# A change to a kernel

A Trainium2 kernel in raw Bass. Each change is traced through the code before it is run; then its result is given, and at the end why.

## The inputs

From the reference program:

~~~python
D_MODEL = 1024
BATCH = 1
SEQ = 256
DEPTH = 1
M_HEADS = 4
M_HEAD_DIM = D_MODEL // (2 * M_HEADS)
M_CHUNK = 64
CONV_W = 4
A_HEADS = 8
A_KV_GROUPS = 2
A_HPG = A_HEADS // A_KV_GROUPS
A_HEAD_DIM = D_MODEL // (2 * A_HEADS)
CMP_BLOCK = 32
CMP_STRIDE = 16
SEL_BLOCK = 64
SEL_TOP_N = 16
WINDOW = 512
Q_BLOCK = 128
FORCED_BONUS = 1e3
NUM_BUCKETS = 32
MAX_DISTANCE = 128
N_EXPERTS = 32
TOP_K = 4
D_EXPERT = D_MODEL
SWIGLU_LIMIT = 7.0
SWIGLU_ALPHA = 1.702
EXPERT_ROWS = 128
EPS = 1e-6
D_MIX = M_HEADS * M_HEAD_DIM + A_HEADS * A_HEAD_DIM
SPLIT_SIZES = (
    M_HEADS * M_HEAD_DIM,
    M_HEADS * M_HEAD_DIM,
    M_HEADS * M_HEAD_DIM,
    M_HEADS * M_HEAD_DIM,
    M_HEADS,
    M_HEADS,
    A_HEADS * A_HEAD_DIM,
    A_KV_GROUPS * A_HEAD_DIM,
    A_KV_GROUPS * A_HEAD_DIM,
    A_KV_GROUPS * A_HEAD_DIM,
    A_KV_GROUPS * A_HEAD_DIM,
    A_KV_GROUPS * A_HEAD_DIM,
    A_KV_GROUPS * A_HEAD_DIM,
    A_HEADS * 3,
)
D_IN = sum(SPLIT_SIZES)
DEPTH_2 = 2
def setup_inputs(seed=0):
    out = dict(first_inputs(seed))
    for name, value in second_inputs(seed + 1).items():
        if name != "x":
            out[name + "_2"] = value
    return out
def setup_inputs(seed=0):
    import zlib
    import numpy as np
    out = dict(_drawn_inputs(seed))
    spreads = {}
    factors = {'g_post_ffn': 3.16,
     'pos_cmp_k': 8.0,
     'b_router': 3.717,
     'b_up': 8.0,
     'b_down': 8.0,
     'q_norm_g_2': 8.0,
     'k_norm_g_2': 7.055,
     'lambda_q1_2': 3.279,
     'subln_g_2': 4.251,
     'b_rg_2': 8.0,
     'b_ig_2': 8.0,
     'rec_norm_g_2': 3.858,
     'norm_ffn_g_2': 3.72}
    for name, (base, spread) in spreads.items():
        noise = np.random.default_rng([zlib.crc32(name.encode()), seed]).standard_normal(out[name].shape)
        drawn = base * np.exp(spread * noise) if base else spread * noise
        out[name] = __import__('jax').numpy.asarray(drawn.astype(out[name].dtype))
    for name, factor in factors.items():
        out[name] = (out[name] * factor).astype(out[name].dtype)
    return out
~~~

## The kernel

This version passes the check below. Parts that the changes do not touch are left out, as marked.

~~~python
import math
from contextlib import ExitStack
import numpy as np
import concourse.bass as bass
from concourse import mybir
F32 = mybir.dt.float32
I32 = mybir.dt.int32
ALU = mybir.AluOpType
ACT = mybir.ActivationFunctionType
AX_X = mybir.AxisListType.X
P = 128
D = 1024
CHUNKS = D // P
S = 256
# ... lines 15 to 20 left out
AH, AG, AD = 8, 2, 64
CMP_BLOCK, CMP_STRIDE = 32, 16
# ... lines 23 to 43 left out
SLOTS, SLOT = 13, 2048
DOUBLE = 2 * SLOT
ANTE, ANTE_AT = 3, 12 * SLOT
EXPERT_DOUBLES = 6
EARLY_SLOTS = 8
# ... lines 49 to 54 left out
    at, out = 0, {}
# ... lines 56 to 66 left out
def constants():
    at, width = const_at()
# ... lines 69 to 87 left out
    cos, sin = np.ones((P, 3, HD2), np.float32), np.zeros((P, 3, ROPE), np.float32)
# ... lines 89 to 107 left out
    out, at = {}, 0
    for name, n in rows.items():
        out[name] = base + at
        at += n
    return out, at
def spread(ap, n):
    return ap.unsqueeze(1).broadcast_to([ap.shape[0], n, ap.shape[1]])
def spread_last(ap, n):
    return ap.unsqueeze(len(ap.shape)).broadcast_to(list(ap.shape) + [n])
class Steps:
    def __init__(self, eng, sem, base=0):
        self.eng, self.sem, self.base, self.n = eng, sem, base, 0
    def __call__(self, ins):
        self.n += 1
# ... lines 122 to 128 stand in the diff
            order.append(("ada", 4 + PAIR_AFTER.index(j)))
    return order + [("w_out", 0), ("ada", 10), ("ada", 11)] + [("w_out", j) for j in range(1, 4)]
def early_places():
    out, at = {}, 0
    for kind, j in EARLY:
        wide = 2 if kind == "ada" else 1
        out[kind, j] = (at, wide)
        at += wide
        assert at % wide == 0
    return out
PAIR_AFTER = (1, 3, 5, 7, 9, 11)
EARLY = early_order()
EARLY_AT = early_places()
W_IN_COLS = [0, 256, 512, 768, C_KC, C_QA, C_QA + 256, C_KS, C_KW, 1024, 1280, 1536, 1792]
def filled_before(slot):
    return sum(1 for n, _ in EARLY_AT.values() if n % EARLY_SLOTS == slot)
SEMS = """consts_in params_in x_in bias_rows_in small_in xr_in
params_turned params_ready x_turned residual_ready trel_made trel_out trel_copied bias_read
bias_turned bias_ready
rstd_ready c_sig side_parts gate_in c_silu ada_made ada_cols params2_read ada_rest_made mod_ready h_ready x1_rows
z_made z_out conv_ready conv_sig qk_ready kcv_ready cmp_made cmp_out const_ready
# ... lines 150 to 152 left out
p_turned pt_ready pv_made ya_ready y_made yg_turned yg_made y_root x1_cols
gain_moved tail_gains sides_made y_squared yg_cols
var_ready y_var n2_var x1_turned n2_summed x1_squared h2_rows routed logits_ready logit_exp_in logit_exp gates_ready
placed listed list_turned table_ready biases_in gates_turned gates_t steps_v steps_a ada_used cmp_w_in rows_copied c_in c_turned params2_in params2_turned lam_in lam_exp lam_read lam_made lru_log""".split()
PASS_SEMS = """sel_ready hot_ready pg_ready bias_used u_free sig_ready act_ready gathered x_rows
scattered x_copied x_turned pg_turned pg_rows act_turned act_t y_rows acc_done steps clamped""".split()
AGAIN = {
    "m_sq": ("params_turned", 1), "m_summed": ("params_ready", 1), "m_root": ("x_turned", 1), "m_y": ("trel_made", 1),
    "m_x": ("residual_ready", 1), "n_sq": ("trel_copied", 1), "n_summed": ("c_in", 32),
    "n_root": ("gate_in", 48), "n_h": ("bias_turned", 1), "xr_made": ("z_made", 15), "xr_out": ("z_out", 15),
    "gt_made": ("bias_ready", 1), "gt_out": ("side_parts", 1), "rows_made": ("params2_turned", 1), "rows_sq": ("var_ready", 1),
    "rows_summed": ("rstd_ready", 2), "rows_root": ("c_sig", 1), "rows_free": ("c_silu", 1), "roped": ("ada_made", 1),
# ... lines 165 to 174 left out
    "f_root": ("y_made", 4), "f_h": ("yg_turned", 4), "gu_made": ("yg_made", 5), "g_sig": ("y_root", 2),
# ... lines 176 to 179 left out
def build(nc, x, c, w_ada, b_ada, g_pre_mix, g_post_mix, g_pre_ffn, g_post_ffn, w_in, b_gates, conv_qk,
          w_cmp_k, w_cmp_v, pos_cmp_k, pos_cmp_v, rel_bias, w_out, w_router, b_router, w_up, b_up,
# ... lines 182 to 192 left out
    with ExitStack() as ctx:
        def sb(name, shape, dt=F32, stack=ctx):
            return stack.enter_context(nc.sbuf_tensor(name, shape, dt))
# ... lines 196 to 198 left out
        slot_in = [ctx.enter_context(nc.semaphore(f"slot_in{i}")) for i in range(SLOTS)]
        pb = [ctx.enter_context(nc.psum_tensor(f"bank{i}", [P, 512], F32)) for i in range(8)]
        mem = sb("ring_and_columns", [P, SLOTS * SLOT + 3 * CHUNKS * T2])
        ring = mem[:, 0:SLOTS * SLOT].rearrange("p (a n) -> p a n", n=SLOT)
        column_tile = lambda i: mem[:, SLOTS * SLOT + CHUNKS * T2 * i:SLOTS * SLOT + CHUNKS * T2 * (i + 1)].rearrange("p (k n) -> p k n", k=CHUNKS)
# ... lines 204 to 214 left out
        ones = sb("ones", [P, P])
# ... lines 216 to 220 left out
        mod = sb("modulation", [P, 48])
# ... lines 222 to 236 left out
        sc = sb("silu_c", [P, CHUNKS])
        one = ExitStack()
        b1 = lambda name, shape, dt=F32: sb(name, shape, dt, one)
        PR1 = b1("param_rows1", [n1, P])
        PR2 = b1("param_rows2", [n2, P])
        POSR = b1("pos_rows", [64, P])
        xin = yT[:].rearrange("p k n -> p (k n)")[:, 0:TT * D].rearrange("p (t d) -> p t d", t=TT)
        rbx = b1("rel_bias_sb", [BUCKETS + 1, AH])
        BG = b1("gate_bias", [MH, 2])
        wga = b1("w_gate_rows", [P, CHUNKS, 32])
        GI = b1("gate_columns", [P, TT, 8])
        XS = b1("row_scale", [P, 3, TT])
        spare = ring[:, EARLY_SLOTS:SLOTS, :].rearrange("p a n -> p (a n)")
        spare_at = [0]
        def in_spare(n):
            a = spare_at[0]
            spare_at[0] += n
            assert spare_at[0] <= (SLOTS - EARLY_SLOTS) * SLOT
            return spare[:, a:a + n]
        PAIRS_L = CMP_STRIDE // 2
        WC = in_spare(CMP_BLOCK * AD).rearrange("p (m kv e) -> p m kv e", kv=2, e=AD)
        ZC = in_spare(8 * (3 + S)).rearrange("p (k n) -> p k n", k=8)
        SG = in_spare(4 * S).rearrange("p (a k n) -> p a k n", a=2, k=2)
        KCV = in_spare(2 * S).rearrange("p (k n) -> p k n", k=2)
        KPF = in_spare(4 * S + PAIRS_L)
        KR = in_spare(AD)[0:AD, :]
        KP = KPF[:, 0:4 * S].rearrange("p (a g k j m) -> p a g k j m", k=2, a=2, g=AG, m=PAIRS_L)
        in_spare((SLOTS - EARLY_SLOTS - 1) * SLOT - spare_at[0])
        MR = in_spare(2 * 512).rearrange("p (a n) -> p a n", a=2)
# ... lines 266 to 272 stand in the diff
        MM = b1("max_rows", [MH, 2, S])
        aC = b1("a_cols", [P, 4 * MH])
        GA = b1("branch_gates", [P, TT, 24])
        CV = b1("conv_out", [P, 8, S])
        GB = CV
        gain_rows = CV[:, 0:4, :].rearrange("p k n -> p (k n)")
        QT = b1("q_nsa", [P, 4, S])
        KD = b1("k_nsa", [P, 4, S])
        VS = b1("v_nsa", [P, 2, TT, P])
        VM = b1("v_mlstm", [P, TT, MH * (MD + 1)])
        VMH = VM[:].rearrange("p t (h n) -> p t h n", h=MH)
        metain = VM[0:META, :, :].rearrange("p t n -> p (t n)")[:, 0:D]
        SO = b1("sig_o", [P, 4, S])
        KC = b1("k_cmp", [P, 2, NCMP])
        VC = b1("v_cmp", [NCMP, 2, AD])
        idle_h = hT[:].rearrange("p k n -> p (k n)")
        idle_s = sq[:].rearrange("p k n -> p (k n)")
        DE = b1("decay", [P, 2, 384])
# ... lines 291 to 304 left out
        NM = b1("neg_max", [P, 16, 2])
        SM = b1("prob_sum", [P, 16, 2])
        GN = b1("gain_sb", [CHUNKS, P])
        one.close()
        two = ExitStack()
# ... lines 310 to 334 left out
        work = b2("pass_work", [P, 4, WIDE])
        gl, sg, ye = (work[:, i, :] for i in range(3))
        act_e = gl
        actT = work[:, 3, :].rearrange("p (c n) -> p c n", n=P)
        last_double = b2("anteroom_last", [P, DOUBLE])
        YC = last_double[:, SLOT:DOUBLE].rearrange("p (k n) -> p k n", k=CHUNKS)
        two.close()
        def slab_src(kind, j):
            if kind == "ada":
                return w_ada[0, :, 512 * j:512 * j + 512].rearrange("(k p) n -> p k n", p=P)
            if kind == "w_in":
                return w_in[0, :, W_IN_COLS[j]:W_IN_COLS[j] + 256].rearrange("(k p) n -> p k n", p=P)
            return w_out[0, :, 256 * j:256 * j + 256].rearrange("(k p) n -> p k n", p=P)
        PAIRS = 2 * AH // 2
# ... lines 349 to 374 stand in the diff
            sp.dma_start(CR[:], c[0].rearrange("(r p) -> r p", p=P)).then_inc(s["c_in"], 16)
            at_ident, at_causal = cat["ident"][0], cat["causal"][0]
            sp.dma_start(cst[:, at_ident:at_causal], consts[:, at_ident:at_causal]).then_inc(s["c_in"], 16)
            sp.dma_start(xin[:], x[0].rearrange("(t p) d -> p t d", p=P)).then_inc(s["x_in"], 16)
            freed = {}
            for kind, j in EARLY:
                n, wide = EARLY_AT[kind, j]
                if (kind, j) == ("w_in", 0):
                    sp.wait_ge(s["trel_out"], 16)
                    skewed = bass.AP(trel, 0, [[1, P], [384, AH], [1, S]])
                    sp.dma_start(GB[:], skewed).then_inc(s["bias_read"], 16)
                if (kind, j) == ("w_in", 2):
                    for a, b in ((at_causal, cat["rev"][0]), (cat["mask"][0], cwidth)):
                        sp.dma_start(cst[:, a:b], consts[:, a:b]).then_inc(s["consts_in"], 16)
                for m in range(n, n + wide):
                    if m >= EARLY_SLOTS:
                        sem, count = early_used(m - EARLY_SLOTS)
# ... lines 392 to 398 stand in the diff
            act.dma_start(cst[0:BUCKETS + 1, at_rev:at_rev + 384], consts[0:BUCKETS + 1, at_rev:at_rev + 384]).then_inc(s["bias_rows_in"], 16)
            act.dma_start(metain[:], meta_tokens_2).then_inc(s["x_in"], 16)
            rows = dict(b_ada=b_ada[0].rearrange("(r p) -> r p", p=P), g_pre_mix=g_pre_mix[0].rearrange("(r p) -> r p", p=P),
                        g_post_mix=g_post_mix[0].rearrange("(r p) -> r p", p=P), g_pre_ffn=g_pre_ffn[0].rearrange("(r p) -> r p", p=P),
                        g_post_ffn=g_post_ffn[0].rearrange("(r p) -> r p", p=P),
                        conv_qk=conv_qk[0].rearrange("w (c p) -> (w c) p", p=P))
            for name, src in rows.items():
                a = r1[name]
                act.dma_start(PR1[a:a + ROWS1[name], :], src).then_inc(s["params_in"], 16)
        def scalar_later_loads(act):
            for a, src in ((0, pos_cmp_k), (CMP_BLOCK, pos_cmp_v)):
                for half in (0, AD):
                    act.dma_start(POSR[a:a + CMP_BLOCK, half:half + AD], src[0]).then_inc(s["params_in"], 16)
            act.dma_start(BG[:], b_gates[0].rearrange("(a h) -> h a", a=2), allow_slow_non_contiguous=True).then_inc(s["gate_in"], 16)
# ... lines 413 to 420 stand in the diff
                        b_rg_2=flat(b_rg_2), b_ig_2=flat(b_ig_2), lru_L_2=flat(lru_L_2), rec_norm_g_2=flat(rec_norm_g_2),
                        subln_g_2=subln_g_2)
            for name, src in rows.items():
                a = r2[name] - n1
                act.dma_start(PR2[a:a + ROWS2[name], :], src).then_inc(s["params2_in"], 16)
            act.dma_start(wr[:], w_router[0].rearrange("(k p) n -> p k n", p=P)).then_inc(s["small_in"], 16)
            act.dma_start(brr[:], b_router).then_inc(s["small_in"], 16)
            for i, (dst, src) in enumerate(((LQ, lambda_q1_2), (LK, lambda_k1_2), (LQ, lambda_q2_2), (LK, lambda_k2_2))):
                act.dma_start(dst[2 * (i // 2):2 * (i // 2) + 2, :], src).then_inc(s["small_in"], 16)
        def gpsimd_block1(pool):
            pool.memset(rbx[BUCKETS:BUCKETS + 1, :], NEG).then_inc(s["const_ready"], 1)
# ... lines 432 to 443 stand in the diff
                blocks = DE4[:, h, :].rearrange("p (b j) -> p b j", b=3)[:, 0:3:2, :]
                pool.tensor_tensor(blocks, blocks, spread(C["causal"], 2), ALU.mult).then_inc(s["decay_masked"], 1)
            pool.wait_ge(s["tail_gains"], 2)
            pool.dma_start(gain_dram.ap(), GN[:]).then_inc(s["gain_moved"], 16)
            pool.wait_ge(s["gain_moved"], 16)
            pool.dma_start(gain_rows, bass.AP(gain_dram, 0, [[0, P], [1, D]])).then_inc(s["gain_moved"], 16)
        def expert_columns(act):
            turned = pb[0][:, 0:WIDE].rearrange("p (c g n) -> p c g n", c=WIDE // P, g=GROUPS)
            for k in range(CHUNKS):
                ins = act.activation(xe[:, k, :], turned[:, k % (WIDE // P), k // (WIDE // P), :], ACT.Identity, bias=PAB[:, 0, k:k + 1], scale=PAB[:, 1, k:k + 1])
            return ins
        def scalar_block1(act):
            st = Steps(act, s["steps_a"])
            act.wait_ge(s["c_turned"], 1)
            act.activation(sc[:], pb[4][:, 448:448 + CHUNKS], ACT.Sigmoid).then_inc(s["c_sig"], 1)
            act.wait_ge(s["trel_made"], 1)
            act.activation(TR, pb[7][0:AH, 0:384], ACT.Copy).then_inc(s["trel_copied"], 1)
            act.wait_ge(s["trel_copied"], 1)
# ... lines 462 to 466 left out
            act.wait_ge(s["const_ready"], 3)
# ... lines 468 to 477 left out
            def z_wait(u):
                act.wait_ge(s["z_made"], u + 1)
# ... lines 480 to 495 left out
            act.activation(GW[:, 2, :], GW[:, 1, :], ACT.Ln, bias=ones[0:MH, 0:1]).then_inc(s["gate_log"], 1)
# ... lines 497 to 501 left out
            for j in range(4):
                z_wait(2 + j)
                if j == 0:
                    act.wait_ge(s["const_ready"], 5)
# ... lines 506 to 594 left out
            for j in range(4):
                if j < 3:
                    act.wait_ge(s["y_made"], j + 1)
# ... lines 598 to 600 left out
                else:
                    act.wait_ge(s["y_made"], 4)
# ... lines 603 to 624 left out
            act.wait_ge(s["logit_exp_in"], 1)
            act.activation(RW[:, 4, :, :], RW[:, 3, :, :], ACT.Exp).then_inc(s["logit_exp"], 1)
            act.wait_ge(q1["gathered"], 1)
            act.activation(xrow, pb[3][:, 0:WIDE], ACT.Copy).then_inc(q1["x_copied"], 1)
            act.wait_ge(q1["x_turned"], 1)
            expert_columns(act).then_inc(q1["x_rows"], 1)
            act.wait_ge(s["lam_in"], 1)
            act.activation(lam_sum[:, 1:2], lam_sum[:, 0:1], ACT.Exp).then_inc(s["lam_exp"], 1)
            st(act.activation(lru_c[:, 1, :], lru_c[:, 0, :], ACT.Exp))
            act.activation(lru_c[:, 2, :], lru_c[:, 1, :], ACT.Ln, bias=ones[:, 0:1]).then_inc(s["lru_log"], 1)
            act.wait_ge(s["gates_turned"], 1)
            act.activation(gtT[:], pb[5][0:E, 0:S], ACT.Copy).then_inc(s["gates_t"], 1)
        def vector_block1(dve):
            st = Steps(dve, s["steps_v"])
# ... lines 639 to 648 stand in the diff
                dve.wait_ge(*early_in("ada", p))
                st(ts(acc, w[:, 0, :], sc[:, 0:1], None, ALU.mult))
                for k in range(1, CHUNKS):
                    ins = stt(acc, w[:, k, :], sc[:, k:k + 1], acc, ALU.mult, ALU.add)
                    if k < CHUNKS - 1:
                        st(ins)
                ins.then_inc(s["ada_used"], 1)
            dve.wait_ge(s["c_sig"], 1)
            tt(sc[:], sc[:], pb[4][:, 448:448 + CHUNKS], ALU.mult).then_inc(s["c_silu"], 1)
            dve.wait_ge(s["var_ready"], 1)
# ... lines 659 to 671 stand in the diff
            dve.wait_ge(s["ada_made"], 1)
            st(tt(mod[:, 0:16], pb[4][:, MOD_AT:MOD_AT + 16], PC[:, 0:16], ALU.add))
            st(stt(A1[:], mod[:, 8:16], 1.0, pc("g_pre_mix", CHUNKS), ALU.add, ALU.mult))
            for k in range(CHUNKS):
                ts(hv[:, k, :], xv[:, k, :], A1[:, k:k + 1], mod[:, k:k + 1], ALU.mult, ALU.add).then_inc(s["h_ready"], 1)
            def conv(j):
                dve.wait_ge(s["z_out"], 3 + j)
                cw = lambda w, ch: PC[:, r1["conv_qk"] + 8 * w + ch:r1["conv_qk"] + 8 * w + ch + 1]
                for w in (3, 2, 1, 0):
                    for ch in (2 * j, 2 * j + 1):
                        src = ZC[:, ch, w:w + S]
                        if w == 3:
                            ins = ts(CV[:, ch, :], src, cw(w, ch), None, ALU.mult)
                        else:
                            ins = stt(CV[:, ch, :], src, cw(w, ch), CV[:, ch, :], ALU.mult, ALU.add)
# ... lines 687 to 698 left out
            row1 = ones[0:MH, 0:1].broadcast_to([MH, S])
# ... lines 700 to 709 left out
            modulation_rows(4)
            conv(2)
            conv(3)
            modulation_rows(5)
            dve.wait_ge(s["z_out"], 7)
            for kv in range(2):
                for half in range(2):
                    for g in range(AG):
                        rows_g = slice(AD * g, AD * g + AD)
                        for odd in range(2):
                            a = pos_at + CMP_BLOCK * kv + CMP_STRIDE * half + odd
                            data = KCV[rows_g, kv, :].rearrange("p (j m odd) -> p j m odd", m=PAIRS_L, odd=2)[:, :, :, odd]
                            ins = tt(KP[AD * odd:AD * odd + AD, half, g, 1 - kv, :, :], data,
# ... lines 723 to 725 left out
            modulation_rows(6)
            silu(1)
            modulation_rows(7)
            silu(2)
            modulation_rows(8)
# ... lines 731 to 764 left out
            modulation_rows(9)
# ... lines 766 to 795 left out
            st(tt(mod[:, 16:40], pb[4][:, MOD_AT + 16:MOD_AT + 40], PC[:, 16:40], ALU.add))
            tt(gt1[:], mod[:, 16:24], pc("g_post_mix", CHUNKS), ALU.mult)
            dve.tensor_copy(AB[:, 0, :], mod[:, 24:32])
            stt(A2, mod[:, 32:40], 1.0, pc("g_pre_ffn", CHUNKS), ALU.add, ALU.mult).then_inc(s["mod_ready"], 1)
# ... lines 800 to 841 left out
            modulation_rows(10)
            modulation_rows(11)
            dve.wait_ge(s["gain_moved"], 32)
            for j in range(4):
# ... lines 846 to 849 left out
                else:
                    dve.wait_ge(s["y_made"], 4)
# ... lines 852 to 857 left out
            st(tt(mod[:, 40:48], pb[4][:, MOD_AT + 40:MOD_AT + 48], PC[:, 40:48], ALU.add))
            tt(gt2[:], mod[:, 40:48], pc("g_post_ffn", CHUNKS), ALU.mult)
# ... lines 860 to 885 left out
            for t in range(TT):
                ins = dve.tensor_tensor_scan(RW[:, 2, t, :], ones[:, 0:E], RW[:, 1, t, :], 0.0, ALU.mult, ALU.add)
# ... lines 888 to 896 left out
            dve.tensor_copy(hot[:], C["four"][0:2 * E, 0:1].broadcast_to([2 * E, CAP])).then_inc(q1["hot_ready"], 1)
# ... lines 898 to 914 left out
            st(dve.tensor_tensor_scan(over[:, 1, :], ones[:, 0:1].broadcast_to([P, OVER]), over[:, 0, :], 0.0, ALU.mult, ALU.add))
# ... lines 916 to 923 left out
            dve.tensor_copy(gx[:, :, E:E * BLOCKS].rearrange("p t (b e) -> p t b e", e=E),
                            gx[:, :, 0:E].unsqueeze(2).broadcast_to([P, TT, BLOCKS - 1, E]))
# ... lines 926 to 936 left out
            ts(table[0:1, 1, :], table[0:1, 0, :], E - 1, None, ALU.bitwise_and)
            dve.tensor_copy(table[0:1, 2, 0:E], done_by).then_inc(s["table_ready"], 1)
            dve.wait_ge(s["lru_log"], 1)
            st(stt(lru_c[:, 0, :], lru, 0.0, lru_c[:, 2, :], ALU.min, ALU.subtract))
            ts(lru_c[:, 1, :], lru_c[:, 0, :], LRU_C, None, ALU.mult)
            ts(lru_c[:, 2, :], lru_c[:, 0, :], -LRU_C, None, ALU.mult)
            dve.wait_ge(s["lam_made"], 1)
            for l in range(L2):
                ins = ts(lam[:, l:l + 1], pb[4][:, l:l + 1], -1.0, -LAM_INIT[l], ALU.mult, ALU.add)
            ins.then_inc(s["lam_read"], 1)
        def tensor_block1(pe):
            mm, tp = pe.matmul, pe.transpose
            ident = C["ident"]
# ... lines 950 to 973 stand in the diff
            tp(pb[4][:, 448:448 + CHUNKS], CR[:], ident[0:CHUNKS, 0:CHUNKS]).then_inc(s["c_turned"], 1)
            pe.wait_ge(s["bias_rows_in"], 32)
# ... lines 976 to 982 stand in the diff
            for t in range(TT):
                pe.wait_ge(s["rstd_ready"], t + 1)
# ... lines 985 to 1003 stand in the diff
                return pb[u % 4]
            def columns(dst, w):
                for k in range(CHUNKS):
                    ins = mm(dst, w(k), hv[:, k, :], start=(k == 0), stop=(k == CHUNKS - 1))
                return ins
            def rows(dst, w, t, first=False):
                for k in range(CHUNKS):
                    if first:
                        pe.wait_ge(s["h_ready"], k + 1)
                    ins = mm(dst, hv[:, k, P * t:P * t + P], w(k), start=(k == 0), stop=(k == CHUNKS - 1))
                return ins
            pe.wait_ge(s["residual_ready"], 1)
            pe.wait_ge(s["gate_in"], 16 * N_GATE)
            for t in range(TT):
                ins = rows(unit(0)[:, 32 * t:32 * t + 32], lambda k: wga[:, k, :], t, first=(t == 0))
            ins.then_inc(s["z_made"], 1)
# ... lines 1020 to 1028 left out
            ins.then_inc(s["z_made"], 1)
            def column_unit(u, j):
                w = arrive("w_in", j)
# ... lines 1032 to 1034 left out
                ins.then_inc(s["z_made"], 1)
            def next_pair(j):
                if j in PAIR_AFTER:
                    p = 4 + PAIR_AFTER.index(j)
                    if p > 4:
                        modulation_columns(p - 1)
                elif j == 12:
                    modulation_columns(9)
# ... lines 1043 to 1068 left out
            def turn_cmp():
                pe.wait_ge(s["cmp_prob"], 1)
                for side in range(2):
                    for t in range(TT):
                        for c in range(4):
                            g, a = 32 * c, S * side + P * t
                            ins = mm(pb[7][g:g + NCMP, a:a + P], CL[:, 8 * side + 4 * t + c, :], ident, start=True, stop=True,
                                     skip_group_check=True)
# ... lines 1077 to 1106 left out
            for br in range(2):
                w = arrive("w_in", 7 + br)
# ... lines 1109 to 1112 left out
                ins.then_inc(s["z_made"], 1)
# ... lines 1114 to 1118 left out
            pe.wait_ge(s["cmp_w_in"], 16 * 2)
            for part in range(2):
                for m in range(PAIRS_L):
                    i, a = PAIRS_L * part + m, (2 * S + PAIRS_L) * part + m
                    ins = mm(pb[5][0:AD, 0:2 * AD], KPF[:, a:a + (AD - 1) * PAIRS_L + 1:PAIRS_L], WC[:, i, :, :],
# ... lines 1124 to 1128 left out
            def value_unit(j):
                w = arrive("w_in", 9 + j)
# ... lines 1131 to 1133 left out
                    if j + t == 0:
                        turn_keys()
                ins.then_inc(s["z_made"], 1)
                next_pair(9 + j)
            value_unit(0)
            spread_rows(2)
            cmp_scores()
            value_unit(1)
            turn_cmp()
            column_unit(13, 11)
            next_pair(11)
            pe.wait_ge(s["qk_ready"], 4)
            for h in range(MH):
                qk(h)
# ... lines 1148 to 1154 stand in the diff
                br = p % 2
                if p == 0:
                    pe.wait_ge(s["row_scaled"], 1)
                if p == 1:
                    pe.wait_ge(s["row_scaled"], MH)
                if p >= 2:
                    pe.wait_ge(s["max_ready"], p - 1)
                for q, keys in ((slice(0, P), slice(0, P)), (slice(P, S), slice(0, S))):
                    for side, h in enumerate(heads_of(p)):
                        dst = score_bank(p, side)[:, 0:P] if q.start == 0 else score_bank(p, side)[:, P:384]
                        ins = mm(dst, QT[half(h), h // 2, q], KD[half(h), 2 * br + h // 4, keys], start=True, stop=True)
                ins.then_inc(s["scored"], 1)
            def turn(p):
                pe.wait_ge(s["prob_scaled"], p + 1)
# ... lines 1169 to 1199 left out
            def router_sides(dst, moving, done):
                for k in range(CHUNKS):
                    g = 32 * (k % 4)
                    ins = mm(dst[g:g + 32, :], wr[:, k, :], moving(k), start=(k < 4), stop=(k >= 4), skip_group_check=True)
                ins.then_inc(s[done], 1)
            pe.wait_ge(s["small_in"], 16 * N_SMALL)
            router_sides(pb[2][:, S:S + 1], lambda k: mod[:, 24 + k:25 + k], "sides_made")
# ... lines 1207 to 1220 left out
            mm(shift, SP[:, S:S + 1].broadcast_to([P, P]), C["four"], start=True, stop=False)
            mm(shift, ones[0:1, :], brr[:], start=False, stop=True).then_inc(s["sides_made"], 1)
# ... lines 1223 to 1237 left out
            def route(j):
                pe.wait_ge(s["yg_cols"], j + 1)
                for t in range(TT):
                    for k in (2 * j, 2 * j + 1):
                        ins = mm(pb[7][:, E * t:E * t + E], YC[:, k, P * t:P * t + P], wr[:, k, :], start=(k == 0 and t == 0), stop=(k == CHUNKS - 1),
                                 skip_group_check=True)
                return ins
            pe.wait_ge(s["ya_ready"], 4)
            for j in range(4):
                if j == 3:
                    modulation_columns(10)
                    modulation_columns(11).then_inc(s["ada_rest_made"], 1)
                    pe.wait_ge(s["yg_made"], 1)
                w = arrive("w_out", j)
# ... lines 1252 to 1254 left out
                ins.then_inc(s["y_made"], 1)
# ... lines 1256 to 1274 left out
            mm(pb[7][:, E:2 * E], ones[:], m0, start=True, stop=False)
            mm(pb[7][:, E:2 * E], C["before"], m1, start=False, stop=True)
            mm(pb[7][:, 2 * E:3 * E], ones[:], m0, start=True, stop=False)
            mm(pb[7][:, 2 * E:3 * E], ones[:], m1, start=False, stop=True).then_inc(s["placed"], 1)
# ... lines 1279 to 1291 left out
        def sync_experts(sp):
            for j in FIRST:
                if j < EARLY_SLOTS // 2:
                    for slot in (2 * j, 2 * j + 1):
                        sp.wait_ge(*early_used(max(n for n in range(N_EARLY) if n % EARLY_SLOTS == slot)))
                elif j == EARLY_SLOTS // 2:
                    sp.wait_ge(s["qk_ready"], 4)
                    sp.wait_ge(s["cmp_out"], 2)
                    sp.wait_ge(s["pv_made"], PAIRS)
                sp.dma_start(as_double(ring_double(j), j), expert_double(0, j)).then_inc(slot_in[2 * j], 16)
            sp.wait_ge(s["x1_turned"], 4)
            sp.wait_ge(s["h2_rows"], 4)
            for j in range(EXPERT_DOUBLES):
                if j >= ANTE:
                    sp.wait_ge(ante_copied, EXPERT_SLABS + 2 * (j - ANTE) + 2)
                sp.dma_start(as_double(anteroom(j % ANTE), j), expert_double(1, j)).then_inc(ante_in[j % ANTE], 16)
            with sp.Fori(2, E) as e:
                for j in range(EXPERT_DOUBLES):
                    sp.wait_ge(ante_copied, EXPERT_SLABS * e + 2 * (j - ANTE) + 2)
                    sp.dma_start(as_double(anteroom(j % ANTE), j), expert_double(e, j)).then_inc(ante_in[j % ANTE], 16)
        def gpsimd_experts(pool):
            pool.sem_inc(ante_copied, EXPERT_SLABS)
            pool.wait_ge(s["table_ready"], 1)
            def copy_in(j, arrived, before):
                pool.wait_ge(ante_in[j % ANTE], arrived)
                for half in range(2):
# ... lines 1318 to 1320 left out
                    pool.tensor_copy(ring[:, k, :], anteroom(j % ANTE)[:, SLOT * half:SLOT * half + SLOT]).then_inc(ante_copied, 1)
# ... lines 1322 to 1328 left out
        def tensor_pass(pe, q):
            mm, tp, ident = pe.matmul, pe.transpose, C["ident"]
            def arrived(j, i, e):
                return (slot_in[j - j % 2], 16 * (filled_before(j - j % 2) + 1)) if type(i) is int else (ante_copied, EXPERT_SLABS * e + (j + 1))
# ... lines 1333 to 1344 left out
            def scatter(i, done):
                pe.wait_ge(q["y_rows"], i + 1)
                pe.wait_ge(q["pg_rows"], i + 1)
                for k in range(WIDE // P):
                    for g in range(GROUPS):
                        r = slice(CAP * g, CAP * g + CAP)
                        ins = mm(pb[4 + (WIDE // P * g + k) // 2][:, S * (k % 2):S * (k % 2) + S], ye[r, P * k:P * k + P], pgt[r, :],
                                 start=False, stop=False, skip_group_check=True)
                ins.then_inc(done, 1)
            def up(i, e, halfway=None):
# ... lines 1355 to 1363 left out
                for k in range(CHUNKS):
# ... lines 1365 to 1367 left out
                    for b, bank in enumerate((bankU0, bankU1)):
                        for g in range(GROUPS):
                            a = D * b + WIDE * g
                            ins = mm(bank[CAP * g:CAP * g + CAP, 0:WIDE], xe[:, k, :], ring[:, k, a:a + WIDE], start=False, stop=(k == CHUNKS - 1))
# ... lines 1372 to 1398 left out
            def turn_gates():
# ... lines 1400 to 1404 left out
                mm(pb[4][:, 0:2], lam_sum[:, 1:2].broadcast_to([4, P]), C["pair"][0:4, :], start=True, stop=True).then_inc(s["lam_made"], 1)
# ... lines 1406 to 1410 left out
            for k in range(CHUNKS):
                ins = mm(pb[4 + k // 2][:, S * (k % 2):S * (k % 2) + S], bdn[:, P * k:P * k + P], gtT[:],
                         start=(k % 2 == 0), stop=False, skip_group_check=True)
# ... lines 1414 to 1448 left out
        def vector_pass(dve, q, count):
# ... lines 1450 to 1456 left out
            def one_hot(e):
                dve.tensor_copy(hot[:], cst[0:2 * E, bass.ds(cat["four"][0] + e, 1)].broadcast_to([2 * E, CAP])).then_inc(q["hot_ready"], 1)
# ... lines 1459 to 1492 left out
        PL = b3("probs_tail", [P, 3, META])
# ... lines 1494 to 1506 left out
        XR = flat_fa[:, 0:4 * (T2 + 3)].rearrange("p (k n) -> p k n", k=4)
# ... lines 1508 to 1569 left out
        def sync_block2(sp):
            last = EXPERT_SLABS * passes(sp)
            for n in range(L2 * LAYER_SLABS):
                l, i = n // LAYER_SLABS, n % LAYER_SLABS
                if n >= SLOTS:
                    sp.wait_ge(*slab_done((n - SLOTS) // LAYER_SLABS, (n - SLOTS) % LAYER_SLABS))
                elif n < EXPERT_SLABS:
                    sp.wait_ge(expert_used, last + (n + 1))
                else:
                    sp.wait_ge(ante_copied, EXPERT_SLABS * E)
                k, w, src = layer_slab(l, i)
                sp.dma_start(slab(n % SLOTS, k, w), src.rearrange("(k p) n -> p k n", p=P)).then_inc(slot_in[n % SLOTS], 16)
            rows_of = out[0].rearrange("(t p) d -> p t d", p=P)
            for half in range(2):
                sp.wait_ge(*at("rows_out", 2 * half + 2))
                a = slice(512 * half, 512 * half + 512)
                sp.dma_start(rows_of[:, :, a], outb[:, :, a]).then_inc(t2["stored"], 16)
            sp.wait_ge(*at("stored", 32))
        def tensor_block2(pe):
            mm, tp, ident = pe.matmul, pe.transpose, C["ident"]
            for k in range(CHUNKS):
                pe.wait_ge(*at("m_y", k // 2 + 1))
                ins = mm(pb[0][:, 0:S], ones[:], sq[:, k, 0:S], start=(k == 0), stop=(k == CHUNKS - 1))
            ins.then_inc(t2["m_summed"], 1)
            def over_partitions(bank, n, sem, count, done):
                pe.wait_ge(*at(sem, count))
                mm(pb[bank][:, 0:n], ones[:], sq[:, 0, 0:n], start=True, stop=True).then_inc(t2[done], 1)
            def slab_in(l, i):
                slot = i % SLOTS
                before = filled_before(slot) + (1 if slot < EXPERT_SLABS and slot % 2 == 0 else 0)
                pe.wait_ge(slot_in[slot], 16 * (before + 4 * l + i // SLOTS + 1))
                return slab(slot, 8, 256) if i < 36 else slab(slot, 11, P)
            for l in range(L2):
                n = NEEDED[l]
                def chunk(bank, w, m, src, columns, made=None):
                    for k in range(CHUNKS):
                        if made:
                            pe.wait_ge(*at(made, 8 * l + k + 1))
                        ins = mm(bank[:, 0:columns], w[:, k, P * m:P * m + P], src[:, k, 0:columns], start=(k == 0), stop=(k == CHUNKS - 1))
# ... lines 1609 to 1661 left out
                for k in range(CHUNKS):
                    for g, w in enumerate((*w_q, *w_k)):
                        ins = mm(pb[0][32 * g:32 * g + 32, 0:256], hT[:, k, S - META:T2], w[:, k, :], start=(k == 0), stop=(k == CHUNKS - 1),
                                 skip_group_check=True)
# ... lines 1666 to 1718 left out
                if l == 0:
                    for c, bank in enumerate((3, 6)):
                        r = slice(HD2 * c, HD2 * c + HD2)
                        for h in range(H2):
                            ins = mm(pb[bank][32 * h:32 * h + 32, 0:META], QT2[r, h, S - META:T2], KT2[r, h, S:T2], start=True, stop=True,
                                     skip_group_check=True)
# ... lines 1725 to 1727 left out
                for c in range(4):
                    ins = mm(pb[0][:, 0:n], ones[:], sq[:, 4 + c, 0:n], start=(c == 0), stop=(c == 3))
# ... lines 1730 to 1733 left out
                for k in range(CHUNKS):
                    for g in range(2):
                        ins = mm(pb[6][32 * g:32 * g + META, 0:256], hT[:, k, S:T2], w_v[g][:, k, :], start=(k == 0), stop=(k == CHUNKS - 1),
                                 skip_group_check=True)
# ... lines 1738 to 1828 left out
        def gpsimd_block2(pool):
            pool.wait_ge(*at("m_y", 1))
            for i, src in enumerate((q_norm_g_2, k_norm_g_2)):
                pool.dma_start(GQ[:, i, :, :], src.unsqueeze(0).broadcast_to([P, L2, HD2])).then_inc(t2["gains_in"], 16)
                pool.dma_start(GTL[HD2 * i:HD2 * i + HD2, :, :], src.unsqueeze(0).broadcast_to([HD2, L2, HD2])).then_inc(t2["gains_in"], 16)
            for l in range(L2):
                if l:
                    pool.wait_ge(*at("gates_made", 4 * l))
                for r, src in enumerate((w_rg_2, w_ig_2)):
                    for half in range(2):
                        pool.dma_start(WG[HD2 * half:HD2 * half + HD2, r, :, :],
                                       src[l].rearrange("(a two) d e -> two d a e", two=2)[half]).then_inc(t2["gate_w_in"], 16)
            pool.wait_ge(t2["gains_in"], 64)
            pool.wait_ge(t2["gate_w_in"], 64 * L2)
        def scalar_block2(act):
            st = Steps(act, t2["steps2_a"])
            def root(dst, src, scale):
                return act.activation(dst, src, ACT.Sqrt, bias=eps[:], scale=scale)
# ... lines 1847 to 2003 left out
        def vector_block2(dve):
# ... lines 2005 to 2026 left out
            for l in range(L2):
# ... lines 2028 to 2056 left out
                for pair in range(2):
                    dve.wait_ge(*at("xr_out", 4 * l + 2 * pair + 2))
                    for w in (3, 2, 1, 0):
                        for c in (2 * pair, 2 * pair + 1):
                            src, cw = XR[:, c, w:w + T2], col("conv_w_2", 16 * l + 4 * w + c)
                            if w == 3:
                                ins = ts(XC[:, c, :], src, cw, col("conv_b_2", 4 * l + c), ALU.mult, ALU.add)
                            else:
                                ins = stt(XC[:, c, :], src, cw, XC[:, c, :], ALU.mult, ALU.add)
# ... lines 2066 to 2176 left out
                for t in tiles:
                    m = P if t < 2 else META
                    dve.wait_ge(*at("o2_turned", o_rows(l, t)))
                    src = pb[(7, 2, 3)[t]][:, 0:H2 * m].rearrange("p (h r) -> p h r", h=H2)
                    ts(yT[:, 0:4, P * t:P * t + m], src, gains[:, l:l + 1], None, ALU.mult).then_inc(t2["att_ready"], 1)
# ... lines 2182 to 2227 left out
        def _(sp):
            sync_block1(sp)
            sync_experts(sp)
            sync_block2(sp)
# ... lines 2232 to 2252 left out
_INS = ['x', 'c', 'w_ada', 'b_ada', 'g_pre_mix', 'g_post_mix', 'g_pre_ffn', 'g_post_ffn', 'w_in', 'b_gates', 'conv_qk',
        'w_cmp_k', 'w_cmp_v', 'pos_cmp_k', 'pos_cmp_v', 'rel_bias', 'w_out', 'w_router', 'b_router', 'w_up', 'b_up',
# ... lines 2255 to 2258 left out
def kernel(**inputs):
# ... lines 2260 to 2265 left out
    for name in _INS + ['consts']:
        a = constants() if name == 'consts' else _np.ascontiguousarray(inputs[name])
        arrays[f"in_{name}_dram"] = a
        args.append(nc.dram_tensor(f"in_{name}_dram", a.shape, _mybir.dt.from_np(a.dtype), kind="ExternalInput").ap())
    for i, (shape, dtype) in enumerate(_OUTS):
        dt = _mybir.dt.from_np(_np.dtype(dtype))
        args.append(nc.dram_tensor(f"out_{i}_dram", shape, dt, kind="ExternalOutput").ap())
# ... lines 2273 to 2276 left out
~~~

## The check

Each version is built for the chip and then run in the instruction-level simulator with its race detector on. The run must end, and the outputs must be finite and agree with the reference within bounds. A version can fail by a data race, a semaphore race, a deadlock, NaN or inf, wrong values, a read of memory that it has not written, or a refusal by the build. The simulator fills memory that was never written with NaN and refuses most reads of bytes that still belong to an earlier tile. The race detector takes semaphore waits and drains, with what follows from them, as order. Queue order serves between TensorE's matmuls and transposes, except in the row-tile case below; on another engine it does not order a compute instruction's write after an earlier compute instruction's read, whatever the distance. It also counts as data races, when nothing orders them, two engines on one PSUM bank and 32-partition quadrant, reads included; two matmuls from different row tiles of one tiling mode into one bank and quadrant; and two Pool instructions in which different Q7 cores both read or both write the same 16 partitions, the cores being counted from each operand's start partition. A wait on an engine's compute instruction covers its earlier compute instructions. Most reads of SBUF or PSUM bytes last written under another tensor's name are refused, padding included.

## Change 1, to the kernel above

~~~diff
--- before.py
+++ after.py
@@ -122,7 +122,7 @@
         ins.then_inc(self.sem, 1)
         self.eng.wait_ge(self.sem, self.base + self.n)
 def early_order():
-    order = [("ada", p) for p in range(4)]
+    order = [("mod", k) for k in range(CHUNKS)]
     for j in range(13):
         order.append(("w_in", j))
         if j in PAIR_AFTER:
@@ -266,7 +266,7 @@
         BQ = b1("bias_tiles", [P, AH, S])
         SP = b1("side_sums", [P, S + 1])
         CR = b1("c_rows", [CHUNKS, P])
-        share = b1("share", [P, 1])
+        share = b1("share", [P, 4])
         A1 = b1("A1", [P, CHUNKS])
         GR = b1("gate_rows", [MH, 2, S])
         GW = b1("gate_work", [MH, 6, S])
@@ -349,26 +349,29 @@
         score_bank = lambda pair, side: pb[(0, 6)[pair % 2] + side]
         heads_of = lambda pair: (2 * (pair // 2), 2 * (pair // 2) + 1)
         MOD_AT = 400
+        FIRST_CHUNKS = 2
         BIAS_BANKS = (5, 6, 7, 3)
         NEAR = (P - CMP_BLOCK) // CMP_STRIDE + 1
         GAIN_AT, PAIR_AT, SIDE_AT = 264, 392, 416
         y_bank = lambda j, t: pb[j] if t == 0 or j < 3 else pb[0]
         y_at = lambda j, t: slice(S * t, S * t + S) if j < 3 else slice(0, S)
-        def mod_bank(p):
-            return 6 + p % 2 if p < 4 else 7
         def slab(slot, k, n):
             return ring[:, slot, 0:k * n].rearrange("p (k n) -> p k n", k=k)
         def early_slab(kind, j):
             n, wide = EARLY_AT[kind, j]
             a = SLOT * (n % EARLY_SLOTS)
             return mem[:, a:a + SLOT * wide].rearrange("p (k n) -> p k n", k=CHUNKS)
+        def early_row(kind, j):
+            return ring[:, EARLY_AT[kind, j][0] % EARLY_SLOTS, :]
         def early_in(kind, j):
             at, _ = EARLY_AT[kind, j]
             slot = at % EARLY_SLOTS
             return slot_in[slot], 16 * sum(1 for n, _ in EARLY_AT.values() if n % EARLY_SLOTS == slot and n <= at)
         def early_used(n):
             kind, j = next(key for key, (at, wide) in EARLY_AT.items() if at <= n < at + wide)
-            return (s["ada_used"], j + 1) if kind == "ada" else (s["z_made"], j + 3) if kind == "w_in" else (s["y_made"], j + 1)
+            if kind in ("mod", "ada"):
+                return s["ada_used"], j + 1 if kind == "mod" else CHUNKS + j - 3
+            return (s["z_made"], j + 3) if kind == "w_in" else (s["y_made"], j + 1)
         N_EARLY = sum(wide for _, wide in EARLY_AT.values())
         N_PARAM, N_PARAM2, N_GATE, N_SMALL = 6 + 4, 9, 3, 2 + 4
         def sync_block1(sp):
@@ -392,7 +395,13 @@
                         if freed.get(sem) != count:
                             sp.wait_ge(sem, count)
                         freed[sem] = count
-                sp.dma_start(early_slab(kind, j), slab_src(kind, j)).then_inc(slot_in[n % EARLY_SLOTS], 16)
+                if (kind, j) == ("w_in", 6):
+                    for kv, src in ((1, w_cmp_k), (0, w_cmp_v)):
+                        sp.dma_start(WC[:, :, kv, :], src[0].rearrange("(m odd) d e -> (odd d) m e", odd=2)).then_inc(s["cmp_w_in"], 16)
+                if kind == "mod":
+                    sp.dma_start(early_row(kind, j), w_ada[0, P * j:P * j + P, 0:SLOT]).then_inc(slot_in[n % EARLY_SLOTS], 16)
+                else:
+                    sp.dma_start(early_slab(kind, j), slab_src(kind, j)).then_inc(slot_in[n % EARLY_SLOTS], 16)
         def scalar_loads(act):
             at_rev = cat["rev"][0]
             act.dma_start(rbx[0:BUCKETS, :], rel_bias).then_inc(s["bias_rows_in"], 16)
@@ -413,8 +422,6 @@
             act.dma_start(wga[:, :, 0:8], w_in[0, :, C_I:C_I + 8].rearrange("(k p) n -> p k n", p=P)).then_inc(s["gate_in"], 16)
             act.dma_start(wga[:, :, 8:32], w_in[0, :, C_GA:C_GA + 24].rearrange("(k p) n -> p k n", p=P)).then_inc(s["gate_in"], 16)
         def scalar_last_loads(act):
-            for kv, src in ((1, w_cmp_k), (0, w_cmp_v)):
-                act.dma_start(WC[:, :, kv, :], src[0].rearrange("(m odd) d e -> (odd d) m e", odd=2)).then_inc(s["cmp_w_in"], 16)
             flat = lambda v: v.rearrange("l (r p) -> (l r) p", p=P)
             rows = dict(norm_mix_g_2=flat(norm_mix_g_2), norm_ffn_g_2=flat(norm_ffn_g_2),
                         conv_w_2=conv_w_2.rearrange("l w (r p) -> (l w r) p", p=P), conv_b_2=flat(conv_b_2),
@@ -432,12 +439,17 @@
             pool.wait_ge(s["const_ready"], 1)
             pool.memset(ones[:], 1.0).then_inc(s["const_ready"], 1)
             pool.memset(eps[:], EPS).then_inc(s["const_ready"], 1)
-            pool.memset(share[:], 1.0 / 32).then_inc(s["const_ready"], 1)
+            pool.memset(share[:], 0.0).then_inc(s["const_ready"], 1)
             pool.memset(ZC[:, :, 0:3], 0.0).then_inc(s["const_ready"], 1)
             pool.memset(KPF[:, 4 * S:4 * S + PAIRS_L], 0.0).then_inc(s["const_ready"], 1)
+            pool.wait_ge(s["const_ready"], 6)
+            for j in range(4):
+                ins = pool.memset(share[32 * j:32 * j + 32, j:j + 1], 1.0 / 32)
+            ins.then_inc(s["const_ready"], 1)
+            pool.wait_ge(s["const_ready"], 7)
             pool.wait_ge(s["x_turned"], 1)
             pool.memset(VMH[:, :, :, MD:MD + 1], 1.0).then_inc(s["const_ready"], 1)
-            pool.wait_ge(s["const_ready"], 7)
+            pool.wait_ge(s["const_ready"], 8)
             pool.wait_ge(s["consts_in"], 32)
             for h in range(MH):
                 pool.wait_ge(s["decay_ready"], h + 1)
@@ -639,10 +651,6 @@
             tt, ts, stt = dve.tensor_tensor, dve.tensor_scalar, dve.scalar_tensor_tensor
             pc = lambda name, n: PC[:, r1[name]:r1[name] + n]
             def modulation_rows(p):
-                if p < 4:
-                    dve.wait_ge(s["ada_used"], p + 1)
-                    dve.tensor_copy(MR[:, p % 2, :], pb[mod_bank(p)][:]).then_inc(s["rows_copied"], 1)
-                    return
                 if p >= 6:
                     dve.wait_ge(s["ada_cols"], p - 5)
                 w, acc = early_slab("ada", p), MR[:, p % 2, :]
@@ -659,13 +667,11 @@
             st(dve.reciprocal(XS[:, 2, :], XS[:, 1, :]))
             for t in range(TT):
                 ts(xin[:, t, :], xin[:, t, :], XS[:, 2, t:t + 1], None, ALU.mult).then_inc(s["rstd_ready"], 1)
-            modulation_rows(0)
-            modulation_rows(1)
             dve.wait_ge(s["params_turned"], 1)
             dve.tensor_copy(PC[:, 0:n1], pb[4][:, 0:n1])
             dve.tensor_copy(PC[:, pos_at:n_cols], pb[4][:, n1:n1 + 64]).then_inc(s["params_ready"], 1)
-            modulation_rows(2)
-            modulation_rows(3)
+            dve.wait_ge(s["ada_used"], CHUNKS)
+            dve.tensor_copy(MR[:, 0, :], pb[6][:]).then_inc(s["rows_copied"], 1)
             dve.wait_ge(s["params_ready"], 1)
             dve.wait_ge(s["residual_ready"], 1)
             dve.wait_ge(s["trel_out"], 16)
@@ -950,24 +956,24 @@
             def arrive(kind, j):
                 pe.wait_ge(*early_in(kind, j))
                 return early_slab(kind, j)
-            def modulation(p):
-                if p >= 2:
-                    pe.wait_ge(s["rows_copied"], p - 1)
-                bank, w = pb[mod_bank(p)], arrive("ada", p)
-                for k in range(CHUNKS):
-                    g = 32 * (k % 4)
-                    ins = mm(bank[g:g + 32, :], sc[:, k:k + 1].broadcast_to([P, 32]), w[:, k, :],
-                             start=(k < 4), stop=(k >= 4), skip_group_check=True)
+            def modulation(k):
+                pe.wait_ge(*early_in("mod", k))
+                w = early_row("mod", k)
+                for j in range(4):
+                    ins = mm(pb[6][32 * j:32 * j + 32, :], sc[:, k:k + 1].broadcast_to([P, 32]), w[:, 512 * j:512 * j + 512],
+                             start=(k == 0), stop=(k == CHUNKS - 1), skip_group_check=True)
                 ins.then_inc(s["ada_used"], 1)
+            def first_columns():
+                pe.wait_ge(s["rows_copied"], 1)
+                for i in range(4):
+                    ins = mm(pb[4][:, MOD_AT + i:MOD_AT + 16:4], MR[:, 0, P * i:P * i + P], share[:], start=True, stop=True)
+                ins.then_inc(s["ada_made"], 1)
             def modulation_columns(p):
-                if p < 4:
-                    pe.wait_ge(s["rows_copied"], p + 1)
-                else:
-                    pe.wait_ge(s["ada_used"], p + 1)
+                pe.wait_ge(s["ada_used"], CHUNKS + p - 3)
                 for i in range(4):
                     a = MOD_AT + 4 * p + i
-                    ins = mm(pb[4][:, a:a + 1], MR[:, p % 2, P * i:P * i + P], share[:] if p < 4 else ones[:, 0:1], start=True, stop=True)
-                if 4 <= p < 11:
+                    ins = mm(pb[4][:, a:a + 1], MR[:, p % 2, P * i:P * i + P], ones[:, 0:1], start=True, stop=True)
+                if p < 11:
                     ins.then_inc(s["ada_cols"], 1)
                 return ins
             pe.wait_ge(s["c_in"], 32)
@@ -976,7 +982,8 @@
             pe.wait_ge(s["const_ready"], 1)
             mm(pb[7][0:AH, 0:384], rbx[:], C["rev"][0:BUCKETS + 1, :], start=True, stop=True).then_inc(s["trel_made"], 1)
             pe.wait_ge(s["c_silu"], 1)
-            modulation(0)
+            for k in range(FIRST_CHUNKS):
+                modulation(k)
             pe.wait_ge(s["x_in"], 32)
             for k in range(CHUNKS):
                 tp(pb[5][:, META * k:META * k + META], metain[:, P * k:P * k + P], ident[0:META, 0:META])
@@ -985,19 +992,15 @@
                 for k in range(CHUNKS):
                     ins = tp(pb[2 * t + k // 4][:, P * (k % 4):P * (k % 4) + P], xin[:, t, P * k:P * k + P], ident)
             ins.then_inc(s["x_turned"], 1)
-            pe.wait_ge(s["trel_copied"], 1)
-            modulation(1)
+            for k in range(FIRST_CHUNKS, CHUNKS - 1):
+                modulation(k)
             pe.wait_ge(s["params_in"], 16 * N_PARAM)
             tp(pb[4][:, 0:n1], PR1[:], ident[0:n1, 0:n1])
             tp(pb[4][:, n1:n1 + 64], POSR[:], ident[0:64, 0:64]).then_inc(s["params_turned"], 1)
-            pe.wait_ge(s["const_ready"], 6)
+            modulation(CHUNKS - 1)
+            pe.wait_ge(s["const_ready"], 7)
             pe.wait_ge(s["params_ready"], 1)
-            modulation_columns(0)
-            modulation(2)
-            modulation_columns(1)
-            modulation(3)
-            modulation_columns(2)
-            modulation_columns(3).then_inc(s["ada_made"], 1)
+            first_columns()
             def unit(u):
                 if u >= 4:
                     pe.wait_ge(s["z_out"], u - 3)
@@ -1148,7 +1151,7 @@
             column_unit(14, 12)
             next_pair(12)
             pe.wait_ge(s["z_out"], 13)
-            pe.wait_ge(s["const_ready"], 7)
+            pe.wait_ge(s["const_ready"], 8)
             for h in range(MH):
                 numerators(h)
             def scores(p):
~~~

### Trace

1. Inventory.
   - `early_order`: eight `("mod", k)` entries replace `("ada", 0..3)`.
   - `share` grows from [P,1] to [P,4].
   - `mod_bank` is gone; `FIRST_CHUNKS`, `early_row` and new `early_used` counts arrive.
   - `sync_block1` issues the two WC loads before `w_in` 6 and row loads for `mod`; `scalar_last_loads` drops WC.
   - Pool: `share` is zeroed, four 32-partition memsets follow, and `const_ready` counts rise by one (7, 8).
   - DVE: four bank copies become one copy of `pb[6]` to `MR[:, 0, :]`.
   - PE: `modulation(k)` accumulates in `pb[6]`, `first_columns` writes `pb[4]` columns 400..415, and the `trel_copied` wait goes.

2. Places. `wide = 2 if kind == "ada" else 1`, so mod 0..7 take n = 0..7, and `w_in` 0 still starts at n = 8. Later places are unchanged: `w_in` 1 at 9, ada 4 at 10 and 11, `w_in` 2 at 12, `w_in` 3 at 13, ada 5 at 14 and 15. The even assertion still holds.

3. Does `early_used` return a proper pair? `return s["ada_used"], j + 1 if kind == "mod" else CHUNKS + j - 3` parses as a tuple whose second member is the conditional. mod 0 gives 1, mod 7 gives 8, ada 4 gives 9 and ada 11 gives 16. PE increments once per chunk (8). DVE increments once per ada 4..11 (9..16). Could a DVE increment come before PE's eighth? DVE runs `dve.wait_ge(s["ada_used"], CHUNKS)` before any `modulation_rows(4)`, so the counts are ordered.

4. Ring reuse. `w_in` 0 waits `ada_used` 1, `w_in` 1 waits 2, and ada 4 (slots 2, 3) waits 3 and 4. `w_in` 2 waits 5, `w_in` 3 waits 6, and ada 5 waits 7 and 8. `w_in` 4 at n = 16 waits on `w_in` 0's `z_made` 3. Each old read finishes before its slot is overwritten.

5. Slot semaphores. Odd slots now receive one more 16. `early_in("w_in", 1)` counts n = 1 and 9, giving 32. Ada 4 counts n = 2 and 10 on slot 2, also 32. `filled_before` counts `EARLY_AT`, so `slab_in` in block 2 gains the same 16 on odd slots, and `arrived` uses even slots, whose counts stay. Can two DMAs on one semaphore mix? The second fill is issued only after PE consumed the first, past its full count.

6. Data of mod k. `w_ada[0, P*j:P*j+P, 0:SLOT]` is [128, 2048] and `early_row` is [128, 2048]. Partition p holds input 128k+p, which matches `sc[:, k:k+1]`. The four matmuls send columns 512j..512j+511 to partitions 32j..32j+31, each one full bank wide. `start=(k == 0)` clears per bank and quadrant as the Trainium skill's PSUM page describes, so the four starts do not clear one another. K is 128 throughout, so there is one row tile. Between k = 1 and k = 2 the transposes go to banks 5 and 0..3; before k = 7 they go to bank 4. Bank 6 is untouched in between.

7. Columns. `MR[32j+r, 0, c]` holds modulation 512j+c. With `share[32j+r, j]` = 1/32, trip i gives output[m, j] = modulation 512j+128i+m. Destination `400+i:416:4` gives four columns, for i = 3: 403, 407, 411, 415. Column 400+4j+i is chunk 4j+i, as `mod[:, 0:16]` expects. All 32 rows of a quadrant are equal, so 1/32 is the right factor. The operands are SBUF fp32 and the output is PSUM, all legal.

8. Is `share` complete when read? The zeroing is the fourth increment. Pool waits for 6 and then writes partitions 32j..32j+31, column j. Core counting starts at each operand's start partition, so core 0 writes partitions that core 2j zeroed. That pair is ordered by `pool.wait_ge(s["const_ready"], 6)`. The four memsets are disjoint in partitions. The last increments to 7, `wait_ge(..., 7)` follows before VMH, and PE waits 7 before `first_columns`. ScalarE's waits for 3 and 5 keep their meaning. The VMH memset makes 8, and both its waiters say 8.

9. Copy and bank hazards. DVE reads `pb[6]` after `ada_used` 8, which sits on the last matmul of k = 7. PE then waits `rows_copied` 1 before anything further. While DVE copies the params from `pb[4]`, PE may run k = 7 in bank 6. `first_columns` enters bank 4 after `params_ready`, whose increment covers both DVE reads. The `c` reads in bank 4 ended before `c_silu`, which PE waited for.

10. Removed wait: `trel_copied` protected ScalarE's read of `pb[7]`. Can PE now write bank 7 too early? Modulation no longer uses bank 7. DVE waits `trel_out` 16, and that DMA takes TR, produced under `trel_copied`. Only afterwards does DVE raise `h_ready`, and PE waits `h_ready` before unit 0. Every later write of bank 7 is therefore behind the read.

11. MR reuse. `modulation_rows(4)` overwrites `MR[:, 0, :]` with no wait of its own. DVE has passed `ada_made` 1, raised by the last matmul of `first_columns`, so the reads are finished. Row 5 takes half 1, which is unused before it. Row 6 waits `ada_cols` 1, from columns(4). `modulation_columns(4)` waits 9 and (11) waits 16, matching step 3. Dropping `4 <=` changes nothing, since only p from 4 up is called.

12. Deadlock? SP issues all eight mods unblocked. PE needs `c_silu`, then mods 0..7, and waits `params_ready` only after k = 7. DVE needs `params_turned`, raised before k = 7, and then count 8. Pool's count 7 does not need `x_turned`. There is no cycle.

13. WC loads. They remain two DMAs of 16 each on `cmp_w_in`, and PE waits 32. SP issues them before `w_in` 6; PE needs them after `w_in` 7 and 8. The destination is WC's own part of the spare slots, and the source and destination patterns are the old ones. No transpose, cast or accumulate is asked of the queue. The expert load into those slots comes later on SP, after `cmp_out` and `pv_made`, which PE reaches past the WC matmuls.

14. The unprinted rows of `AGAIN` cannot be checked for `rows_copied`, `ada_used` or `const_ready`; `ada_made` there still totals 1. Growth of 12 bytes per partition is small.

15. Weighing: no fault was found. The riskiest new access is the four Pool memsets over freshly zeroed `share`, closed by the wait for `const_ready` 6; next is bank 7 without its wait, closed by `trel_out` through `h_ready`. The forecast is that the version passes.

Verdict before the run: it passes the check (chance of passing: 87 in 100).

### Result

The version passed the check. It also gave the right result on a Trainium2 chip.

## Why change 1 passed

A near version failed with a data race:

~~~text
RaceCondition: Serialization hazard (Pool instruction with Q7 core 2 writing SBUF partitions 32-47 then Pool instruction with Q7 core 0 writing SBUF partitions 32-47): the earlier instruction is Pool instruction #10 and engine Pool is only synchronized with Pool instructions through #8 when the current instruction issues; two Q7 cores both reading, or both writing, the same 16 SBUF partitions at the same time can corrupt data and hang the Pool engine (seen on trn2 hardware). Make the Pool engine wait for the earlier instruction's completion before it issues the current one.
Earlier instruction:
[cut]
~~~

From that version to this one:

~~~diff
--- before.py
+++ after.py
@@ -443,8 +443,9 @@
             pool.memset(ZC[:, :, 0:3], 0.0).then_inc(s["const_ready"], 1)
             pool.memset(KPF[:, 4 * S:4 * S + PAIRS_L], 0.0).then_inc(s["const_ready"], 1)
-            pool.wait_ge(s["const_ready"], 4)
+            pool.wait_ge(s["const_ready"], 6)
             for j in range(4):
                 ins = pool.memset(share[32 * j:32 * j + 32, j:j + 1], 1.0 / 32)
             ins.then_inc(s["const_ready"], 1)
+            pool.wait_ge(s["const_ready"], 7)
             pool.wait_ge(s["x_turned"], 1)
             pool.memset(VMH[:, :, :, MD:MD + 1], 1.0).then_inc(s["const_ready"], 1)
~~~

The delicate place is the Pool sequence that fills `share`. `pool.memset(share[32 * j:32 * j + 32, j:j + 1], 1.0 / 32)` starts at partition 32j. Cores are counted from the operand's start, so at j = 1 core 0 writes partitions 32-47. In a full-height memset core 2 writes those.

The detector compares cores and partitions, not bytes, so the memsets of `ZC[:, :, 0:3]` and `KPF[:, 4 * S:4 * S + PAIRS_L]` conflict too, though they touch other tensors. They are the fifth and sixth `const_ready` increments. The near version waited for 4, which covers the zeroing of `share` but neither of these. Its message, core 2 then core 0 on 32-47, synchronized through #8 with #10 outstanding, likely names the `KPF` memset against the j = 1 memset. `pool.wait_ge(s["const_ready"], 6)` covers both.

The added wait for 7 does the same before the full-height `VMH` memset. The printed `x_turned` chain does not depend on count 7; no run of a version with 6 but without that wait is shown.

The rule is in the check's text and the message: two Q7 cores both reading, or both writing, the same 16 partitions need a wait or an explicit drain between them. The Trainium skill's GPSIMD page adds that consecutive Pool instructions are no barrier between cores.

The trace in hindsight. The forecast was right. Step 8 decided it: it counts cores from the operand's start, finds core 0 against core 2j, and names the waits for 6 and for 7. Step 8 is incomplete: it names only the zeroing of `share`, which a wait for 4 already orders, and leaves out the `ZC` and `KPF` memsets that make 6 necessary. Step 15 again rests the Pool risk on `share` alone. Step 14 rested on the left-out rows of `AGAIN`; the pass settles that doubt for the simulator's check. The result also bears out step 10 on the dropped `trel_copied` wait and step 12 on deadlock.

To carry over. When a Pool instruction is added whose operand starts at another partition than its neighbours' operands, check that a wait or an explicit drain on Pool covers every earlier Pool instruction in which another core reads the same 16 partitions where this one reads them, or writes them where this one writes them, even on a different tensor, and that the next full-height one is ordered in turn.
